# A change to a kernel

A Trainium2 kernel in Tile. Each change is traced through the code before it is run; then its result is given, and at the end why.

## The inputs

From the reference program:

~~~python
D_MODEL = 1024
BATCH = 1
SEQ = 256
DEPTH = 2
MIX_W = D_MODEL // 4
N_BRANCH = 4
CHUNK = 64
EPS = 1e-6
ROPE_BASE = 10000.0
CONV_K = 4
RET_HEADS = 4
RET_DK = MIX_W // RET_HEADS
RET_DV = MIX_W // RET_HEADS
SSD_HEADS = 4
SSD_P = MIX_W // SSD_HEADS
SSD_N = 128
SSD_GROUPS = 2
SSD_CONV_CH = MIX_W + 2 * SSD_GROUPS * SSD_N
GLA_HEADS = 4
GLA_DK = MIX_W // (2 * GLA_HEADS)
GLA_DV = MIX_W // GLA_HEADS
GLA_RANK = 16
GLA_TAU = 16.0
ML_HEADS = 4
ML_DK = MIX_W // ML_HEADS
ML_DV = MIX_W // ML_HEADS
D_FF = 2816
N_EXPERTS = 8
TOP_K = 2
EXPERT_FF = 2816
IN_SIZES = (
    MIX_W, MIX_W, MIX_W, MIX_W,
    MIX_W, SSD_CONV_CH, SSD_HEADS,
    GLA_HEADS * GLA_DK, GLA_HEADS * GLA_DK, MIX_W, MIX_W, GLA_RANK,
    2 * MIX_W, MIX_W, MIX_W, ML_HEADS, ML_HEADS,
    N_BRANCH * D_MODEL,
)
IN_COLS = sum(IN_SIZES)
MIX_WIDTH = D_MODEL
ATTN_WIDTH = MIX_WIDTH // 2
POOL_WIDTH = MIX_WIDTH - ATTN_WIDTH
HEAD_DIM = 64
N_HEADS = ATTN_WIDTH // HEAD_DIM
N_KV_HEADS = 2
def setup_inputs(seed=0):
    out = dict(first_inputs(seed))
    for name, value in second_inputs(seed + 1).items():
        if name != "x":
            out[name + "_2"] = value
    return out
def setup_inputs(seed=0):
    import zlib
    import numpy as np
    out = dict(_drawn_inputs(seed))
    spreads = {}
    factors = {'ret_norm_g': 7.205,
     'ssd_conv_b': 3.326,
     'ssd_norm_g': 4.197,
     'gla_b_alpha': 3.688,
     'gla_norm_g': 4.197,
     'ml_conv_b': 4.495,
     'ml_b_i': 64.0,
     'ml_norm_g': 8.0,
     'ffn_norm_g': 2.792,
     'b_in_2': 4.612,
     'g_pre_mix_2': 3.868,
     'g_post_mix_2': 4.072,
     'g_pre_ffn_2': 3.47,
     'g_post_ffn_2': 4.366}
    for name, (base, spread) in spreads.items():
        noise = np.random.default_rng([zlib.crc32(name.encode()), seed]).standard_normal(out[name].shape)
        drawn = base * np.exp(spread * noise) if base else spread * noise
        out[name] = jnp.asarray(drawn.astype(out[name].dtype))
    for name, factor in factors.items():
        out[name] = (out[name] * factor).astype(out[name].dtype)
    return out
~~~

## The kernel

This version passes the check below. Parts that the changes do not touch are left out, as marked.

~~~python
import math
import numpy as np
import concourse.bass as bass
import concourse.tile as tile
from concourse import mybir
F32 = mybir.dt.float32
F32R = mybir.dt.float32r
I32 = mybir.dt.int32
U32 = mybir.dt.uint32
AF = mybir.ActivationFunctionType
ALU = mybir.AluOpType
PSUM = bass.MemoryType.PSUM
AX = mybir.AxisListType
P = 128
T = 256
D = 1024
KD = D // P
# ... lines 18 to 36 left out
    def add(self, name, n):
        self.at[name] = (self.n, n)
        self.n += n
# ... lines 40 to 70 left out
def constants():
# ... lines 72 to 78 left out
    inv = (np.float32(10000.0) ** (-np.arange(32, dtype=np.float32) / np.float32(32))).astype(np.float32)
    ang = (np.arange(T, dtype=np.float32)[None, :] * inv[i % 32][:, None]).astype(np.float64)
# ... lines 81 to 128 left out
def host_arrays(i):
# ... lines 130 to 134 left out
    par, par2 = (np.zeros((P, q.n), np.float32) for q in (PAR, PAR2))
# ... lines 136 to 140 left out
    for l in range(2):
# ... lines 142 to 151 left out
        put(f"sbias{l}", i["ssd_dt_bias"][l], slice(SD_ROW, SD_ROW + 4))
        put(f"sbias{l}", i["ml_b_i"][l], slice(SI_ROW, SI_ROW + 4))
        put(f"sbias{l}", i["ml_b_f"][l], slice(SF_ROW, SF_ROW + 4))
        put(f"alog{l}", i["ssd_a_log"][l], slice(SD_ROW, SD_ROW + 4))
        put(f"walpha{l}", i["gla_w_alpha"][l], slice(GA_ROW, GA_ROW + 16))
# ... lines 157 to 167 left out
    out["par"], out["par2"] = par, par2
    out["cst"], out["cst2"], out["decay"], out["ident"] = constants()
    out["x"] = i["x"][0].T.reshape(KD, P, T).transpose(1, 0, 2).reshape(P, KD * T)
    out["cbc"] = np.broadcast_to(i["c_2"].reshape(1, D), (P, D))
    out["pos"] = np.broadcast_to(i["positions_2"].reshape(1, T), (P, T))
    def kcols(w, width=256):
        return w.reshape(KD, P, -1, width).transpose(2, 1, 0, 3).reshape(-1, P, KD * width)
    def krows(w, nk=2):
        return w.reshape(-1, nk, P, D).transpose(0, 2, 1, 3).reshape(-1, P, nk * D)
    for l in range(2):
# ... lines 178 to 180 left out
        small = np.zeros((D, P), np.float32)
        for n, r in (("sdt", SD_ROW), ("mi", SI_ROW), ("mf", SF_ROW), ("ga", GA_ROW)):
            small[:, r:r + _OFF[n][1]] = c(n)
        parts = [np.concatenate([small if q == "small" else c(q) for q in n.split("|")], 1) for n in WIN_ORDER if n != "gk"]
# ... lines 185 to 206 left out
class Prog:
# ... lines 208 to 211 left out
    def tile(self, pool, shape, tag, dt=F32, bufs=None):
        self.n += 1
        return pool.tile(list(shape), dt, tag=tag, name=f"{tag}_{self.n}", bufs=bufs)
    def w(self, shape, tag, dt=F32, bufs=2):
        return self.tile(self.work, shape, tag, dt, bufs)
    def par(self, name, j=0, n=1, rows=slice(0, P)):
        lay, t = (PAR, self.par_t) if name in PAR.at else (PAR2, self.par2_t)
        o = lay.at[name][0] + j
        return t[rows, o:o + n]
# ... lines 221 to 223 left out
    def cst2(self, name):
        o, n = CST2.at[name]
        return self.cst2_t[:, o - self.cst2_o:o - self.cst2_o + n]
    def after(self, later, earlier):
        self.tc.add_manual_dep(later.ins, earlier.ins.name,
# ... lines 229 to 231 left out
    def group(self, name):
# ... lines 233 to 238 left out
        if self.loaded is not None and not self.tabled:
            self.after(p, self.loaded)
        self.loaded, self.tabled = p, []
    def act(self, out, in_, func, **kw):
        i = self.nc.scalar.activation(out, in_, func, **kw)
        if func not in (AF.Copy, AF.Identity, AF.Square, AF.Abs):
            self.after(i, self.loaded)
            self.tabled.append(i)
        return i
    def wait(self, *ins, late=False):
        if late:
            for i in ins:
                for u in self.settled:
                    if i.ins.engine == u.ins.engine:
                        self.after(i, u)
        elif self.holds:
            n, urgent = self.holds[0]
            for i in ins:
                for u in urgent:
                    if i.ins.engine == u.ins.engine:
                        self.after(i, u)
            self.holds[0] = (n - 1, urgent)
            if n == 1:
                self.holds.pop(0)
    def in_order(self):
        return self.tc.manual_schedule(engines={self.nc.vector.engine, self.nc.scalar.engine})
    def stt(self, out, a, s, b, op0, op1):
        return self.nc.vector.scalar_tensor_tensor(out, a, s, b, op0, op1)
    def mul(self, out, a, b):
        return self.nc.vector.tensor_tensor(out, a, b, ALU.mult)
    def add(self, out, a, b):
        return self.nc.vector.tensor_tensor(out, a, b, ALU.add)
    def sub(self, out, a, b):
        return self.nc.vector.tensor_tensor(out, a, b, ALU.subtract)
    def split(self, hi, lo, src):
        return self.nc.scalar.copy(hi, src), self.sub(lo, src, hi.bitcast(F32))
# ... lines 275 to 280 left out
    def ps(self, tag):
        return self.tile(self.psum, [P, 512], tag, bufs=self.banks[tag])
    def slot(self, tag, n, dt=F32, where=None):
        base, more = self.BASE[tag], self.more.get(tag, 0)
        if where is None:
# ... lines 286 to 291 left out
    def chunk(self, src, n=2048, where=None, cuts=1, spare=None):
        raw = self.slot("raw", 2048, where=where)
        for j in range(0, n, n // cuts):
            self.nc.sync.dma_start(raw[:, j:j + n // cuts], src[:, j:j + n // cuts])
        out = []
        for j in range(0, n, 1024):
            if spare is not None:
                for c in range(j, j + 1024, 512):
                    hi, lo = spare(), spare()
                    self.split(hi, lo, raw[:, c:c + 512])
                    out.append((hi, lo))
# ... lines 303 to 310 stand in the diff
        self.first = [self.chunk(q, where="base", cuts=cuts) for q in self.next]
    def kmajor(self, halves, width):
        out = []
        for hi, lo in halves:
            h, l = (t.rearrange("p (k c) -> p k c", c=width) for t in (hi, lo))
            out += [(h[:, k], l[:, k]) for k in range(hi.shape[-1] // width)]
        return out
    def wmode(self, ps, ws, xh, xl, ncol=2, start=True, stop=True):
        for k, (wh, wl) in enumerate(ws):
            for c in range(ncol):
                cs = slice(c * P, (c + 1) * P)
                self.mm3(ps[:, c * T:(c + 1) * T], wh[:, cs], wl[:, cs], xh[:, k], xl[:, k],
                         start and k == 0 and c == 0, stop and k == len(ws) - 1)
    def tmode(self, ps, ws, xh, xl):
        for k, (wh, wl) in enumerate(ws):
            for b in range(2):
                ts = slice(b * P, (b + 1) * P)
                self.mm3(ps[:, b * T:(b + 1) * T], xh[:, k, ts], xl[:, k, ts], wh, wl, k == 0 and b == 0, k == len(ws) - 1)
    def small(self, shape, tag, bufs=2):
        return self.tile(self.pers, shape, tag, F32, bufs)
    def square_sums(self, n, scale=None, tag="mm", add=None):
        s = self.small([P, 512], "sqs")
        ps = self.ps(tag)
        m = self.nc.tensor.matmul
        def put(i, pair):
            sq = s if i == 0 else self.small([P, 2, T], "xg", 3).rearrange("p k t -> p (k t)")
            for c in range(1 if scale is None else 2):
                cs = slice(0, 512) if scale is None else slice(c * T, c * T + T)
                self.act(sq[:, cs], pair[:, cs], AF.Square, **({} if scale is None else {"scale": scale(2 * i + c)}))
            if 0 < i < n - 1:
                (add or self.nc.gpsimd.tensor_tensor)(s, s, sq, ALU.add)
            if i == n - 2:
                for c in range(2):
                    m(ps[:, :T], self.ones, s[:, c * T:c * T + T], start=c == 0, stop=False)
            if i == n - 1:
                for c in range(2):
                    self.summed = m(ps[:, :T], self.ones, sq[:, c * T:c * T + T], start=False, stop=c == 1)
            return ps[:, :T]
        return put
    def rsqrt(self, ms, scale, eps=None):
        r = self.w([P, 512], "t2", bufs=self.TB) if ms.shape[-1] == 512 else self.small([P, T], "rstd")
        self.act(r, ms, AF.Ln, scale=scale, bias=self.eps)
        self.act(r, r, AF.Exp, scale=-0.5)
# ... lines 354 to 358 left out
    def begin(self, g, shift=None, fin=None, alias=False):
        nc = self.nc
        W = T if shift is None else T + 2
        if alias:
            hi, lo = ([self.w([P, 512], t, F32, n).bitcast(F32R).rearrange("p (k t) -> p k t", k=2) for _ in range(4)]
                      for t, n in (("gate", self.GT), ("m2", 4)))
        else:
            hi, lo = ([self.w([P, 2, W], t, F32R, 4) for _ in range(4)] for t in ("unh", "unl"))
        if shift is not None:
            for dp in range(4):
                sv = shift[:, 2 * dp:2 * dp + 2][:, :, None].to_broadcast([P, 2, 2])
                nc.scalar.copy(hi[dp][:, :, T:], sv)
                self.sub(lo[dp][:, :, T:], sv, hi[dp][:, :, T:].bitcast(F32))
        self.un = g, shift, hi, lo
        out = [self.places(("sm", "sm"), W) for _ in range(2)]
        first = [self.kmajor(q, 256) for q in self.first]
        stat = self.square_sums(4)
        stat2 = None if fin is None else self.square_sums(4, fin)
        with self.in_order():
            self.tail(0)
            for k in range(KD):
                dp, j = divmod(k, 2)
                h, l = hi[dp][:, j, :T], lo[dp][:, j, :T]
                i = self.act(h, self.x[:, k], AF.Copy, scale=g(k))
                if k < KD - 1:
                    self.tail(k + 1)
                self.holds = [(self.HOLD, (i, self.stt(l, self.x[:, k], g(k), h.bitcast(F32), ALU.mult, ALU.subtract)))]
                if j:
                    ms = stat(dp, self.pair(dp))
                    ms2 = None if fin is None else stat2(dp, self.pair(dp))
        r = r1 = self.rsqrt(ms, 1.0 / D)
        if fin is not None:
            r = self.small([P, T], "rstd")
            t = self.small([P, T], "hf", 1)
            self.mul(t, ms2, r1)
            self.mul(t, t, r1)
            self.act(t, t, AF.Ln, scale=1.0 / D, bias=self.eps)
            self.act(t, t, AF.Exp, scale=-0.5)
            self.mul(r, t, r1)
        for k in range(KD):
            for q in range(2):
                for i in self.raw_step(out[q], first[q], k):
                    if k == KD - 1:
                        self.after(i, self.summed)
# ... lines 403 to 409 stand in the diff
        if W == T:
            ps = self.ps(tags[0])
            return [ps[:, c * T:c * T + T] for c in range(2)]
        return [self.ps(t)[:, :W] for t in tags]
    def raw_step(self, out, ws, k):
        g, shift, hi, lo = self.un
        wh, wl = ws[k]
        dp, j = divmod(k, 2)
        return [self.mm3(out[c], wh[:, c * P:c * P + P], wl[:, c * P:c * P + P], hi[dp][:, j], lo[dp][:, j],
                         k == 0 and (c == 0 or shift is not None), k == KD - 1) for c in range(2)]
    def raw(self, chunk, *tags):
        out = self.places(tags, T if self.un[1] is None else T + 2)
        ws = self.kmajor(chunk, 256)
        for k in range(KD):
            self.raw_step(out, ws, k)
        return out
    def settle(self, r, urgent=None):
        g, shift = self.un[:2]
        hh = self.tile(self.pers, [P, KD, T], "hh", F32R, 1)
        hl = self.tile(self.pers, [P, KD, T], "hl", F32R, 1)
        hs = []
        def scaled(dp):
# ... lines 432 to 438 stand in the diff
                if dp < 3:
                    scaled(dp + 1)
                ks = slice(2 * dp, 2 * dp + 2)
                if shift is not None:
                    for j in range(2):
                        self.act(hs[dp][:, j], hs[dp][:, j], AF.Identity, bias=shift[:, 2 * dp + j:2 * dp + j + 1])
                i, j = self.split(hh[:, ks], hl[:, ks], hs[dp])
        self.settled = (i, j)
        if urgent is not None:
            self.holds.append((2, urgent))
        self.holds.append((6, (i, j)))
        self.tabled.append(i)
        return hh, hl
    def rstd_of(self, pieces, scale):
        ps = self.ps("sm")
        for n, x in enumerate(pieces):
            sq = self.small([P, 2, T], "xg", 3).rearrange("p k t -> p (k t)")
            self.act(sq[:, :T], x, AF.Square)
            self.nc.tensor.matmul(ps[:, :T], self.ones, sq[:, :T], start=n == 0, stop=n == len(pieces) - 1)
        return self.rsqrt(ps[:, :T], scale)
    def conv(self, ps, wname, bname, j0, pad, r=None):
        y = self.w([P, 2, T], "u", bufs=self.UB)
        if r is None:
            v = ps.rearrange("p (c t) -> p c t", c=2)
            self.nc.scalar.copy(pad[:, :, 3:], v)
        else:
            v = pad[:, :, 3:]
            for c in range(2):
                self.mul(v[:, c], ps[c], r)
        for c in range(2):
# ... lines 469 to 475 stand in the diff
        r, t = slice(64 * (h % 2), 64 * (h % 2) + 64), h // 2
        m = self.nc.tensor.matmul
        m(ps[:, 0:256], k[r, t, 0:128], q[r, t, :], start=True, stop=True)
        m(ps[:, 256:384], k[r, t, 128:256], q[r, t, 128:256], start=True, stop=True)
    def values(self, po, h, v, s, tile=None, vs=None):
        t, r = (h // 2, slice(64 * (h % 2), 64 * (h % 2) + 64)) if tile is None else tile
        vs = slice(64 * h, 64 * h + 64) if vs is None else vs
        m = self.nc.tensor.matmul
        m(po[r, t * T:(t + 1) * T], v[:, 0, vs], s[:, 0:256], start=t == 0, stop=False, skip_group_check=True)
        m(po[r, t * T + 128:(t + 1) * T], v[:, 1, vs], s[:, 256:384], start=False, stop=True, skip_group_check=True)
    def row(self, src, r, ps):
        self.nc.tensor.matmul(ps, self.ident[:, r:r + 1].to_broadcast([P, P]), src, start=True, stop=True)
    def seg(self, rows, r, colT, h):
        ps = self.ps("sm")
# ... lines 490 to 492 left out
        for b in range(2):
            self.stt(c[:, b], ps[:, b * P:(b + 1) * P], colT[:, b, r + h:r + h + 1], self.cst("cmask"), ALU.add, ALU.min)
        self.act(e.rearrange("p (b i) -> p b i", b=3)[:, 0::2], c, AF.Exp)
        self.act(e[:, 128:256], ps[:, 128:256], AF.Exp, bias=colT[:, 2, r + h:r + h + 1])
        return e
    def headnorm(self, o, g, gate, extra=None):
# ... lines 499 to 501 left out
        ps = self.ps("sm")
        nc.tensor.matmul(ps, self.cst("bones"), sq, start=True, stop=True)
        if extra is None:
            r = self.rsqrt(ps, 1.0 / 64)
        else:
            ms = self.w([P, 512], "t2", bufs=self.TB)
            self.stt(ms, ps, 1.0 / 64, extra, ALU.mult, ALU.add)
            r = self.w([P, 512], "t2", bufs=self.TB)
            self.act(r, ms, AF.Ln)
            self.act(r, r, AF.Exp, scale=-0.5)
        y = self.w([P, 512], "t2", bufs=self.TB)
        for t in range(2):
            c = slice(t * T, (t + 1) * T)
            self.stt(y[:, c], o[:, c], g(t), r[:, c], ALU.mult, ALU.mult)
        if gate is not None:
            self.mul(y, y, gate.rearrange("p c t -> p (c t)"))
        return y
    def ysplit(self, y):
        yh = self.w([P, 2, T], "yh", F32R, bufs=2)
        yl = self.w([P, 2, T], "yl", F32R, bufs=2)
        self.split(yh.rearrange("p c t -> p (c t)"), yl.rearrange("p c t -> p (c t)"), y)
        return yh, yl
    def gla(self, sm, gq, gk, l):
        nc = self.nc
        ps = self.ps("sm")
        nc.tensor.matmul(ps[:, :T], self.par(f"walpha{l}", 0, 128, slice(GA_ROW, GA_ROW + 16)), sm[GA_ROW:GA_ROW + 16, :],
# ... lines 528 to 530 left out
        b = self.par(f"glab{l}")
        nc.vector.tensor_scalar(z, ps[:, :T], b, 0.0, ALU.add, ALU.min)
        self.act(az, ps[:, :T], AF.Abs, bias=b)
        self.act(az, az, AF.Exp, scale=-1.0)
        self.act(az, az, AF.Ln, bias=1.0)
        self.sub(z, z, az)
        nc.vector.tensor_scalar(z, z, 1.0 / 16.0, None, ALU.mult)
        g = self.w([P, T], "glag", bufs=1)
        for b in range(2):
            c = slice(b * P, (b + 1) * P)
            nc.vector.tensor_tensor_scan(g[:, c], self.ones, z[:, c], 0.0, ALU.mult, ALU.add)
        qm = self.w([P, 4, T], "qm", bufs=1)
        for h in range(4):
            nc.vector.tensor_scalar(qm[:, h], gq, self.cst("hm")[:, h:h + 1], None, ALU.mult)
# ... lines 545 to 547 left out
        self.act(e[:, :P], g[:, :P], AF.Exp, scale=-1.0, bias=g[:, P - 1:P])
        self.act(e[:, P:], g[:, P:], AF.Exp)
        kt = self.w([P, T], "g1", bufs=self.GB)
        self.mul(kt[:, :P], gk[:, :P], e[:, :P])
        qt = self.w([P, 4, P], "m2", bufs=4)
        self.mul(qt, qm[:, :, P:], e[:, None, P:].to_broadcast([P, 4, P]))
        ps = self.ps("sm")
# ... lines 555 to 557 left out
        for n, lv in enumerate(LEVELS):
# ... lines 559 to 561 left out
            self.sub(d.rearrange("p (n r) -> p n r", n=nb), g.rearrange("p (n r) -> p n r", n=nb),
                     gv[:, :, 0, lv - 1:lv].to_broadcast([P, nb, 2 * lv]))
            self.act(dv[:, :, 0], dv[:, :, 0], AF.Exp, scale=-1.0)
            self.act(dv[:, :, 1], dv[:, :, 1], AF.Exp)
            kt = self.gk_t[n % 2]
            self.mul(kt.rearrange("p (n w s) -> p n w s", w=2, s=lv)[:, :, 0], gk.rearrange("p (n w s) -> p n w s", w=2, s=lv)[:, :, 0],
                     dv[:, :, 0])
            qt = self.w([P, 2, 4, 64], "m2", bufs=4)
            ps = self.ps("sm")
            pv = ps.rearrange("p (b h i) -> p b h i", b=2, h=4)
            for b in range(2):
                c = slice(b * P, (b + 1) * P)
# ... lines 574 to 576 left out
                self.mul(qt[:, b].rearrange("p h (n s) -> p h n s", s=lv), qv, ev[:, None].to_broadcast([P, 4, nh, lv]))
                nc.tensor.matmul(pv[:, b], kt[:, c], qt[:, b], start=True, stop=True)
            for b in range(2):
                sv = s[:, :, 256 * b:256 * b + 128].rearrange("p h (n w s) -> p h n w s", w=2, s=lv)[:, :, :, 1]
                mk = lm[:, n].bitcast(U32).rearrange("p (n s) -> p n s", s=lv)
                nc.vector.copy_predicated(sv, mk[:, None].to_broadcast([P, 4, nh, lv]),
                                          pv[:, b].rearrange("p h (n s) -> p h n s", s=lv))
        idm = self.ident.bitcast(U32)
        for b in range(2):
            ps = self.ps("sm")
            c = slice(b * P, (b + 1) * P)
            nc.tensor.matmul(ps, gk[:, c], qm[:, :, c], start=True, stop=True)
            nc.vector.copy_predicated(s[:, :, 256 * b:256 * b + 128], idm[:, None].to_broadcast([P, 4, P]),
                                      ps.rearrange("p (h i) -> p h i", h=4))
        return s
    def mixers(self, l):
# ... lines 593 to 595 left out
        r, pss = self.begin(lambda k: self.par("mixg" + g, k), alias=True)
# ... lines 597 to 601 left out
        def wps(n):
            ps = self.ps("mm")
            self.wmode(ps, self.kmajor(chunk(n), 256), hh, hl)
# ... lines 605 to 609 left out
        pss += [self.raw(chunk(n), "mm") for n in ("sx", "sb")]
        hh, hl = self.settle(r)
        self.group("silu")
        mq = self.conv(pss[0], "mconvw" + g, "mconvb" + g, 0, self.pad[0], r)
        mk = self.conv(pss[1], "mconvw" + g, "mconvb" + g, 2, self.pad[1], r)
        sx = self.conv(pss[2], "sconvw" + g, "sconvb" + g, 0, self.pad[0], r)
        sb = self.conv(pss[3], "sconvw" + g, "sconvb" + g, 2, self.pad[1], r)
        sc = self.conv(wps("sc"), "sconvw" + g, "sconvb" + g, 4, self.pad[0])
# ... lines 618 to 621 left out
        ps = wps("small|gq")
        sm, gq, gk = self.w([P, T], "sml", bufs=1), self.w([P, T], "gqs", bufs=1), self.w([P, T], "gks", bufs=1)
# ... lines 624 to 626 left out
        bias = self.par("sbias" + g)
        nc.scalar.copy(sm, ps[:, :T])
        self.act(z, ps[:, :T], AF.Identity, bias=bias)
        self.act(az, ps[:, :T], AF.Abs, bias=bias)
        e = self.w([P, T], "g1", bufs=self.GB)
        self.act(e, az, AF.Exp, scale=-1.0)
# ... lines 633 to 636 left out
        self.stt(u, u, -1.0, e, ALU.add, ALU.subtract)
        self.act(e, ln, AF.Exp, scale=-1.0)
# ... lines 639 to 657 left out
        pt = self.ps("sm")
# ... lines 659 to 672 left out
        self.act(em, em, AF.Exp, scale=-2.0)
# ... lines 674 to 676 left out
        psk = self.ps("mm")
# ... lines 678 to 681 left out
        psv = self.ps("mm")
        self.tmode(psv, self.kmajor(chunk("gv"), 256), hh, hl)
        nc.scalar.copy(flat(gv), psv)
        po = self.ps("sm")
# ... lines 686 to 689 left out
        psv = self.ps("mm")
# ... lines 691 to 695 left out
            ps = self.ps("sm")
            self.scores(h, mk, mq, ps)
            self.stt(s[:, h], ps[:, :384], 0.125, e, ALU.mult, ALU.mult)
        po, pd, pe = self.ps("sm"), self.ps("sm"), self.ps("sm")
# ... lines 700 to 712 left out
        pt = self.ps("sm")
# ... lines 714 to 719 left out
            ps = self.ps("sm")
# ... lines 721 to 726 left out
        po = self.ps("sm")
# ... lines 728 to 742 left out
            p2 = self.ps("sm")
# ... lines 744 to 751 left out
        psv = self.ps("mm")
# ... lines 753 to 758 left out
            ps = self.ps("sm")
# ... lines 760 to 762 left out
        po = self.ps("sm")
# ... lines 764 to 770 left out
            ps = self.ps("mm")
# ... lines 772 to 815 left out
        for dp in range(4):
# ... lines 817 to 827 left out
        for dp in range(4):
            pss.append(self.ps("mm"))
# ... lines 830 to 841 left out
    def ffn(self, w1, w3, w2, begun, shifted=False, filler=0):
# ... lines 843 to 851 left out
                    acc.append(self.ps("mm"))
                self.wmode(acc[dp], [(a[:, dp * 256:dp * 256 + 256], b[:, dp * 256:dp * 256 + 256]) for a, b in ws], gh, gl,
                           start=f == 0, stop=f == nfp - 1)
        before = None
        for f in range(nfp):
            if f == 1:
                out = [self.raw(self.chunk(w[f]), *t) for w, t in ((w1, ("mm", "mm")), (w3, ("mm", "sm")))]
                hh, hl = self.settle(r, urgent)
# ... lines 860 to 871 left out
                    ps = self.ps("sm")
# ... lines 873 to 875 left out
            if f < 2 and shifted:
                for c in range(2):
                    uc = u[:, c * T:c * T + T]
# ... lines 879 to 885 left out
            urgent = self.split(gh.rearrange("p c t -> p (c t)"), gl.rearrange("p c t -> p (c t)"), u)
# ... lines 887 to 889 left out
            if f == 1:
                self.wait(self.act(self.cact, self.cact, AF.Silu), late=True)
# ... lines 892 to 920 left out
        ps = self.ps("sm")
# ... lines 922 to 949 left out
    def gather(self, sel, rank, rg, iota, meanwhile=None):
# ... lines 951 to 960 left out
                ps = self.ps("sm")
# ... lines 962 to 970 left out
        pt = self.ps("sm")
# ... lines 972 to 975 left out
        st = self.small([P, T], "rstd").bitcast(F32R)
# ... lines 977 to 982 left out
    def up(self, cx, f, w1, w3, where=None, here=None):
        xh, xl, _, sc = cx
# ... lines 985 to 987 left out
        for n, w in enumerate((w1, w3)):
            ps = self.ps("mm")
            for j in range(2 if f < 5 else 1):
                ws = self.kmajor(here[j] if here is not None and n == 0 else self.chunk(w(2 * f + j), where=where), width)
                for k, (a, b) in enumerate(ws):
                    kk = 4 * j + k
                    self.mm3(ps[:, :width], xh[:, kk], xl[:, kk], a, b, kk == 0, kk == KD - 1)
            pp.append(ps)
        rs = sc[:, 0:1]
        self.act(u[:, :width], pp[0][:, :width], AF.Silu, scale=rs)
        self.stt(u[:, :width], pp[1][:, :width], rs, u[:, :width], ALU.mult, ALU.mult)
        return u, gh
    def down(self, py, f, u, w2, where=None):
# ... lines 1001 to 1004 left out
        pt = self.ps("sm")
# ... lines 1006 to 1008 left out
        self.split(gh[:, :width], gl[:, :width], pt[:, :width])
        for j in range(nk // 2):
            ws = self.kmajor(self.chunk(w2(2 * f + j), where=where), 1024)
            for k, (a, b) in enumerate(ws):
                c = slice((2 * j + k) * P, (2 * j + k + 1) * P)
                for n in range(2):
                    ns = slice(512 * n, 512 * n + 512)
                    self.mm3(py[n], gh[:, c], gl[:, c], a[:, ns], b[:, ns], f == 0 and j == 0 and k == 0,
                             f == 5 and j == nk // 2 - 1 and k == 1)
    def gated(self, cx, py):
        gate = cx[3][:, 1:2]
        h, l = (self.w([P, D], n, F32R, 1) for n in ("myh", "myl"))
        for n in range(2):
            c = slice(512 * n, 512 * n + 512)
            self.act(h[:, c], py[n], AF.Copy, scale=gate)
            self.stt(l[:, c], py[n], gate, h[:, c].bitcast(F32), ALU.mult, ALU.subtract)
        return h, l
    def scatter(self, cx, ys):
        for dp in range(4):
            ps = self.ps("mm")
# ... lines 1029 to 1033 left out
    def tokens(self, dp):
        nc = self.nc
        m = nc.tensor.matmul
        if dp == 0:
            self.group("nle")
            self.hth, self.htl = (self.tile(self.pers, [P, KD, T], n, F32R, 1).rearrange("p (b k) t -> p b (k t)", b=2)
                                  for n in ("hh", "hl"))
            self.logits = self.ps("sm")
            self.squares = self.small([P, 512], "sqs").rearrange("p (j t) -> p j t", j=2)
            self.wr = self.small([P, KD, NE], "wr", 1)
            self.mul(self.wr, self.par("router", 0, KD * NE).rearrange("p (k e) -> p k e", k=KD),
                     self.par("ffng1", 0, KD)[:, :, None].to_broadcast([P, KD, NE]))
        if dp == 3:
            self.sums = self.ps("sm")
        for j in range(2):
            self.tail(2 * dp + j)
        hf = self.small([P, 2, T], "xg", 3)
        pt = self.ps("sm")
        for j in range(2):
            k = 2 * dp + j
            self.act(hf[:, j], self.x[:, k], AF.Copy, scale=self.par("ffng1", k))
            for b in range(2):
                m(self.logits[:, b * NE:(b + 1) * NE], self.x[:, k, b * P:b * P + P], self.wr[:, k], start=k == 0 and b == 0,
                  stop=k == KD - 1, skip_group_check=True)
# ... lines 1058 to 1060 left out
        sq = self.squares if dp == 0 else self.small([P, 2, T], "xg", 3)
        self.act(sq.rearrange("p j t -> p (j t)"), self.pair(dp), AF.Square)
        if dp in (1, 2):
            nc.gpsimd.tensor_tensor(self.squares, self.squares, sq, ALU.add)
        if dp == 3:
            for b in range(2):
                for n, t in enumerate((self.squares, sq)):
                    for j in range(2):
                        m(self.sums[:, b:b + 1], t[:, j, b * P:b * P + P], self.ones[:, 0:1],
                                        start=b == 0 and n == 0 and j == 0, stop=n == 1 and j == 1, skip_group_check=True)
        sort = lambda: self.split(*(t[:, :, dp * 2 * P:(dp + 1) * 2 * P] for t in (self.hth, self.htl)),
# ... lines 1072 to 1075 left out
    def moe(self):
# ... lines 1077 to 1080 left out
        iota = self.cst2("iota")
        most = self.w([P, 1], "most", I32, 1)
        def meanwhile():
            self.act(rg[:, :, 0], self.sums[:, :2], AF.Ln, scale=1.0 / D, bias=self.eps)
            self.act(rg[:, :, 0], rg[:, :, 0], AF.Exp, scale=-0.5)
# ... lines 1086 to 1090 left out
        def w(name, e):
            return lambda j: self.a[name][11 * e + j]
        before, late, cx = None, None, tokens(0, meanwhile)
        for e in range(NE):
            py = None
            for f in range(6):
                u = self.up(cx, f, w("moe1", e), w("moe3", e), here=self.first if e == 0 and f == 0 else None)
                if f == 4:
                    follow = None if e == NE - 1 else tokens(e + 1)
                if late is not None:
                    self.scatter(*late)
                    late = None
                if before is not None:
                    self.down(*before[:4])
                    if before[1] == 5:
                        late = before[4], self.gated(before[4], before[0])
                if f == 0:
                    py = [self.ps("sm") for _ in range(2)]
                before = (py, f, u, w("moe2", e), cx)
            if e == 0:
                packed = self.w([P, NE, 8], "packed", bufs=1)
                for n, t in enumerate((sel, rank, rg[:, :, 0:1].to_broadcast([P, 2, NE]), rg[:, :, 1:])):
# ... lines 1113 to 1117 left out
        self.ahead()
        self.down(*before[:4], where="more")
        self.scatter(before[4], self.gated(before[4], before[0]))
        with self.tc.If(nc.values_load(most[0:1, 0:1], min_val=0, max_val=T) > CAP):
            with self.tc.For_i(0, NE, 1) as e:
                mine = self.w([P, 4, 2, 1], "mine", bufs=1)
                nc.sync.dma_start(mine.rearrange("p n b o -> p (n b o)"), lists[bass.ds(e, 1)].rearrange("e p c -> p (e c)"))
                w1, w3, w2 = (lambda j, w=w: self.a[w][bass.ds(e * 11 + j, 1)].rearrange("e p c -> p (e c)")
                              for w in ("moe1", "moe3", "moe2"))
                cx = self.gather(mine[:, 0], mine[:, 1], lambda b: mine[:, 2:4, b, 0], iota[:, CAP:2 * CAP])
                py = [self.ps("sm") for _ in range(2)]
                for f in range(6):
                    u = self.up(cx, f, w1, w3, where="more")
                    self.down(py, f, u, w2, where="more")
                self.scatter(cx, self.gated(cx, py))
        self.tail = lambda k: None
    def rotary_tables(self):
        nc = self.nc
# ... lines 1136 to 1147 stand in the diff
                    part = math.ldexp(math.floor(math.ldexp(math.frexp(rest)[0], 11)), math.frexp(rest)[1] - 11)
# ... lines 1149 to 1162 stand in the diff
        nc = self.nc
        for _ in range(n):
            l, m = divmod(self.step, 48)
            self.step += 1
            t = self.w([P, D], "ada", bufs=3) if raw is None else raw()
            nc.sync.dma_start(t, self.a[f"ada{l}"][m])
            j = self.w([P, D], "junk", mybir.dt.bfloat16, 1) if junk is None else junk()
            self.wait(nc.vector.tensor_tensor_reduce(j, t, self.cact, 1.0, self.par("adab", self.step - 1), ALU.mult, ALU.add,
                                                     self.mod[l][:, m:m + 1]), late=True)
    def post(self, acc, g, gate):
        gg = self.small([P, 8], "gg")
        self.mul(gg, g, gate)
        put = self.square_sums(4, tag="sm", add=self.nc.vector.tensor_tensor)
        for dp in range(4):
            ms = put(dp, acc[dp])
        r = self.rsqrt(ms, 1.0 / D)
        def tail(k):
            t = self.w([P, 512], "t2", bufs=self.TB)[:, :T]
            self.stt(t, self.half(acc, k), gg[:, k:k + 1], r, ALU.mult, ALU.mult)
            self.add(self.x[:, k], self.x[:, k], t)
        self.tail = tail
    def gain(self, g, scale):
        gs = self.w([P, 8], "gs", bufs=2)
        self.stt(gs, scale, 1.0, g, ALU.add, ALU.mult)
        return gs
    def attention(self, l, mod, cos, sin):
# ... lines 1189 to 1192 left out
        gs = self.gain(self.par("gprem" + g, 0, 8), mod[:, 8:16])
        fin = None
        if l == 0:
            fin = lambda k: self.par("fing", k)
            self.mul(gs, gs, self.par("fing", 0, 8))
        shift = mod[:, 0:8]
        r, out, *final = self.begin(lambda k: gs[:, k:k + 1], shift, fin)
        win = self.a[f"win2{l}"]
        bin_ = self.par("bin" + g, 0, 10)
        qk = self.w([P, 6, T], "qk", bufs=1)
        bias = self.w([P, 10], "bias", bufs=1)
        def evac(ps, j, dst):
# ... lines 1205 to 1226 stand in the diff
            nc.tensor.transpose(ps[:, b * P:(b + 1) * P], qk[:, 5, b * P:(b + 1) * P], self.ident)
        nc.scalar.copy(v.rearrange("p b c -> p (b c)"), ps[:, :T])
        heads = [h for t in range(4) for h in (t, t + 4)]
        mx, sm = self.w([P, 8, 2], "mx", bufs=1), self.w([P, 8, 2], "smx", bufs=1)
        es = self.w([P, 8, 2], "es", bufs=1)
        pr = self.w([P, 8, 384], "pr", bufs=1)
        wm = self.cst2("wmask")
        sk = self.par("sinks" + g, 0, 8)
        blocks = ((0, slice(0, 128)), (1, slice(128, 384)))
        def softmax(n):
            for h in heads[2 * n:2 * n + 2]:
                t, rows = h % 4, slice(64 * (h // 4), 64 * (h // 4) + 64)
                ps = self.ps("sm")
                m(ps[:, :128], qk[rows, t, :128], qk[rows, 4, :128], start=True, stop=True)
                m(ps[:, 128:384], qk[rows, t, 128:], qk[rows, 4, :], start=True, stop=True)
# ... lines 1242 to 1255 stand in the diff
            for h in heads[4 * j:4 * j + 4]:
                pt = self.ps("sm")
                for q in range(3):
                    nc.tensor.transpose(pt[:, q * P:(q + 1) * P], pr[:, h, q * P:(q + 1) * P], self.ident)
                s = self.w([P, 384], "s2", bufs=3)
                nc.scalar.copy(s, pt[:, :384])
                kv = h // 4
# ... lines 1263 to 1291 stand in the diff
                m(ps[:, :T], pw[:, q], up[:, q], start=True, stop=True)
                sc = self.par("pscale" + g, q)
                self.act(mh[:, q], ps[:, :T], AF.Copy, scale=sc)
                self.stt(ml[:, q], ps[:, :T], sc, mh[:, q].bitcast(F32), ALU.mult, ALU.subtract)
        acc = []
        def out_chunk(j, where=None):
            ws = self.kmajor(self.chunk(self.a[f"wout2{l}"][j], where=where), D)
            if j == 3:
                self.ahead()
            k = slice(2 * j, 2 * j + 2)
            for dp in range(4):
                if j == 0:
                    acc.append(self.ps("mm"))
# ... lines 1305 to 1318 stand in the diff
        out_chunk(1)
        out_chunk(2, "more")
        out_chunk(3, "more")
        self.post(acc, self.par("gpostm" + g, 0, 8), mod[:, 16:24])
    def ffn2(self, l, mod, filler):
        g = f"2{l}"
        self.group("nle")
        gs = self.gain(self.par("gpref" + g, 0, 8), mod[:, 32:40])
        begun = self.begin(lambda k: gs[:, k:k + 1], mod[:, 24:32])
        self.group("silu")
        acc = self.ffn(self.a[f"wg2{l}"], self.a[f"wu2{l}"], self.a[f"wd2{l}"], begun, True, filler)
        self.group("nle")
        self.post(acc, self.par("gpostf" + g, 0, 8), mod[:, 40:48])
    HOLD = 4
    UB, TB, GB, SB, GT, YB = 11, 4, 6, 2, 6, 2
    ADA = (12, 28, 12, 36, 8)
    BASE = {"raw": 3, "wh": 4, "wl": 4}
    def run(self):
        from contextlib import ExitStack
        tc, nc = self.tc, self.nc
        with ExitStack() as ctx:
            def pool(name, **kw):
                return ctx.enter_context(tc.tile_pool(name=name, bufs=1, **kw))
            self.pers, self.ring, self.psum = pool("pers"), pool("ring"), pool("psum", space=PSUM)
# ... lines 1343 to 1359 stand in the diff
            nc.vector.memset(self.eps, EPS)
            self.mod = [self.tile(self.pers, [P, 48], f"mod{l}") for l in range(2)]
            self.tail = lambda k: None
            self.step = 0
            phases = (
                (self.mix0, {}, ("ffn1", 0), ("ffn3", 0)),
                (self.ff0, {"raw": 3, "wh": 3, "wl": 3}, ("win1", 0), ("win1", 1)),
                (self.mix1, {}, ("moe1", 0), ("moe1", 1)),
                (self.moe1, {"raw": 5, "wh": 3, "wl": 3}, ("win20", 2), ("win20", 0)),
                (self.att0, {"raw": 2, "wh": 3, "wl": 3}, ("wg20", 0), ("wu20", 0)),
                (self.ffb0, {"raw": 3, "wh": 4, "wl": 4}, ("win21", 2), ("win21", 0)),
                (self.att1, {"raw": 2, "wh": 3, "wl": 3}, ("wg21", 0), ("wu21", 0)),
                (self.ffb1, {"raw": 3, "wh": 4, "wl": 4}),
            )
            for n, (phase, self.more, *follow) in enumerate(phases):
                self.next = [a[name][j] for name, j in follow]
                self.turn = {"raw": 2}
                if self.more:
                    self.turn.update({"wh": 4, "wl": 4})
                with tc.tile_pool(name=f"work{n}", bufs=1, reuse_waits="tile") as self.work:
                    done = phase()
                    if done is not None:
# ... lines 1382 to 1390 left out
    def load_cst2(self, a, b):
        self.cst2_o, self.cst2_t = a, self.w([P, b - a], "cst2", bufs=1)
        self.nc.sync.dma_start(self.cst2_t, self.a["cst2"][:, a:b])
    def mix(self, l):
        nc = self.nc
        self.cst_t = self.load("cst", CST.n, "cst")
        self.pad = [self.w([P, 2, T + 3], f"pad{j}", bufs=1) for j in range(2)]
        for t in self.pad:
# ... lines 1399 to 1404 left out
        self.ones_v = self.ones.rearrange("p (b c) -> p b c", b=2)
# ... lines 1406 to 1417 left out
    def moe1(self):
        self.load_cst2(CST2.at["inv"][0], CST2.n)
# ... lines 1420 to 1422 left out
    def att(self, l):
        self.load_cst2(0, CST2.at["inv"][0])
# ... lines 1425 to 1445 left out
def kernel(**inputs):
# ... lines 1447 to 1453 left out
    out = nc.dram_tensor("out_0_dram", [P, KD, T], F32, kind="ExternalOutput").ap()
# ... lines 1455 to 1457 left out
    y = np.asarray(r.results[0]["out_0_dram"]).reshape(P, KD, T)
    return np.ascontiguousarray(y.transpose(2, 1, 0).reshape(1, T, D))
~~~

## The check

Each version is built for the chip and then run in the instruction-level simulator with its race detector on. The run must end, and the outputs must be finite and agree with the reference within bounds. A version can fail by a data race, a semaphore race, a deadlock, NaN or inf, wrong values, a read of memory that it has not written, or a refusal by the build. The simulator fills memory that was never written with NaN and refuses most reads of bytes that still belong to an earlier tile. Tile gives a tile its slot at its first write; tiles of one tag take their slots in the order in which the code first writes them, while other ready work may be reordered; a deadlock over slots is found when the kernel is built.

## Change 1, to the kernel above

~~~diff
--- before.py
+++ after.py
@@ -303,8 +303,10 @@
                 continue
             hi = self.slot("wh", 1024, F32R, where)
             lo = self.slot("wl", 1024, F32R, where)
-            ins = self.split(hi, lo, raw[:, j:j + 1024])
-            self.wait(*ins)
+            w = min(1024, n // cuts)
+            for c in range(0, 1024, w):
+                ins = self.split(hi[:, c:c + w], lo[:, c:c + w], raw[:, j + c:j + c + w])
+                self.wait(*ins)
             out.append((hi, lo))
         return out
     def ahead(self, cuts=1):
@@ -403,7 +405,7 @@
         if fin is not None:
             def final():
                 for k in range(KD):
-                    self.stt(self.x[:, k], self.x[:, k], fin(k), r1, ALU.mult, ALU.mult)
+                    nc.gpsimd.scalar_tensor_tensor(self.x[:, k], self.x[:, k], fin(k), r1, ALU.mult, ALU.mult)
             return r, out, final
         return r, out
     def places(self, tags, W):
@@ -432,7 +434,7 @@
             hs.append(self.small([P, 2, T], "xg", 3))
             for j in range(2):
                 k = 2 * dp + j
-                self.stt(hs[dp][:, j], self.x[:, k], g(k), r, ALU.mult, ALU.mult)
+                (self.nc.vector if shift is not None or urgent is not None else self.nc.gpsimd).scalar_tensor_tensor(hs[dp][:, j], self.x[:, k], g(k), r, ALU.mult, ALU.mult)
         with self.in_order():
             scaled(0)
             for dp in range(4):
@@ -469,7 +471,9 @@
             self.act(y[:, c], v[:, c], AF.Identity, scale=self.par(wname, (j0 + c) * 4 + 3), bias=self.par(bname, j0 + c))
         for c in range(2):
             for j in range(3):
-                self.stt(y[:, c], pad[:, c, j:j + T], self.par(wname, (j0 + c) * 4 + j), y[:, c], ALU.mult, ALU.add)
+                i = self.stt(y[:, c], pad[:, c, j:j + T], self.par(wname, (j0 + c) * 4 + j), y[:, c], ALU.mult, ALU.add)
+                if r is not None and c + j == 0:
+                    self.wait(i, late=True)
         self.act(y, y, AF.Silu)
         return y
     def scores(self, h, k, q, ps):
@@ -1136,12 +1140,12 @@
         q = self.w([P, 4, T], "myl", bufs=1)
         ang, k, t, pi = q[:, 0], q[:, 1], q[:, 2], q[:, 3].bitcast(I32)
         nc.sync.dma_start(pi, self.a["pos"])
-        nc.vector.tensor_copy(ang, pi)
-        nc.vector.tensor_scalar(ang, ang, self.cst2("inv"), None, ALU.mult)
+        nc.gpsimd.tensor_copy(ang, pi)
+        nc.gpsimd.tensor_scalar(ang, ang, self.cst2("inv"), None, ALU.mult)
         magic = 1.5 * 2.0 ** 23
         for step in (2048.0, 1.0):
-            nc.vector.tensor_scalar(k, ang, 1.0 / (2.0 * math.pi * step), magic, ALU.mult, ALU.add)
-            nc.vector.tensor_scalar(k, k, -magic, None, ALU.add)
+            nc.gpsimd.tensor_scalar(k, ang, 1.0 / (2.0 * math.pi * step), magic, ALU.mult, ALU.add)
+            nc.gpsimd.tensor_scalar(k, k, -magic, None, ALU.add)
             rest = 2.0 * math.pi * step
             for n in range(4):
                 if n < 3:
@@ -1149,14 +1153,14 @@
                 else:
                     part = rest
                 rest -= part
-                self.stt(ang, k, -part, ang, ALU.mult, ALU.add)
+                nc.gpsimd.scalar_tensor_tensor(ang, k, -part, ang, ALU.mult, ALU.add)
         cos, sin = self.tile(self.pers, [P, T], "cos2", bufs=1), self.tile(self.pers, [P, T], "sin2", bufs=1)
         lim = 3.1415925
-        nc.vector.tensor_scalar(t, ang, lim, -lim, ALU.min, ALU.max)
+        nc.gpsimd.tensor_scalar(t, ang, lim, -lim, ALU.min, ALU.max)
         self.act(sin, t, AF.Sin)
-        nc.vector.tensor_scalar(sin, sin, self.cst2("invs"), None, ALU.mult)
+        nc.gpsimd.tensor_scalar(sin, sin, self.cst2("invs"), None, ALU.mult)
         self.act(t, ang, AF.Abs)
-        nc.vector.tensor_scalar(t, t, -1.0, math.pi / 2, ALU.mult, ALU.add)
+        nc.gpsimd.tensor_scalar(t, t, -1.0, math.pi / 2, ALU.mult, ALU.add)
         self.act(cos, t, AF.Sin)
         return cos, sin
     def modulate(self, n, raw=None, junk=None):
@@ -1205,22 +1209,22 @@
             self.mul(dst, ps[:, :T], r)
             self.add(bias[:, j:j + 1], ps[:, T:T + 1], bin_[:, j:j + 1])
             nc.scalar.activation(dst, dst, AF.Identity, bias=bias[:, j:j + 1])
-        def rotate(c):
+        def rotate(c, eng=nc.vector):
             n = c.stop - c.start
             ps = self.ps("sm")
             m(ps[:, :n * T], self.cst2("perm2"), qk[:, c].rearrange("p n t -> p (n t)"), start=True, stop=True)
             t = self.w([P, 512], "t2", bufs=4)
             tv, pv = (q[:, :n * T].rearrange("p (n t) -> p n t", n=n) for q in (t, ps))
-            self.mul(qk[:, c], qk[:, c], cos[:, None].to_broadcast([P, n, T]))
+            eng.tensor_tensor(qk[:, c], qk[:, c], cos[:, None].to_broadcast([P, n, T]), ALU.mult)
             self.mul(tv, pv, sin[:, None].to_broadcast([P, n, T]))
-            self.add(qk[:, c], qk[:, c], tv)
+            eng.tensor_tensor(qk[:, c], qk[:, c], tv, ALU.add)
         for n, p in ((4, out[0][0]), (0, out[1][0]), (1, out[1][1]), (5, out[0][1])):
             evac(p, n, qk[:, n])
         rotate(slice(4, 5))
         rotate(slice(0, 2))
         for n, p in enumerate(self.raw(self.chunk(win[1]), "mm", "mm")):
             evac(p, 2 + n, qk[:, 2 + n])
-        rotate(slice(2, 4))
+        rotate(slice(2, 4), nc.gpsimd)
         v = self.w([P, 2, P], "v2", bufs=1)
         ps = self.ps("sm")
         for b in range(2):
@@ -1242,14 +1246,17 @@
                 for b, c in blocks:
                     nc.vector.tensor_tensor_reduce(pr[:, h, c], ps[:, c], wm[:, c], 0.125, sk[:, h:h + 1], ALU.add, ALU.max,
                                                    mx[:, h, b:b + 1])
-                nc.vector.tensor_scalar(mx[:, h], mx[:, h], -1.0, None, ALU.mult)
+            two = slice(n, None, 4)
+            nc.vector.tensor_scalar(mx[:, two], mx[:, two], -1.0, None, ALU.mult)
+            for h in heads[2 * n:2 * n + 2]:
                 for b, c in blocks:
                     self.act(pr[:, h, c], pr[:, h, c], AF.Exp, bias=mx[:, h, b:b + 1], accum_out=sm[:, h, b:b + 1])
                 self.act(es[:, h], mx[:, h], AF.Exp, bias=sk[:, h:h + 1])
-                self.add(es[:, h], es[:, h], sm[:, h])
-                nc.vector.reciprocal(es[:, h], es[:, h])
+            self.add(es[:, two], es[:, two], sm[:, two])
+            nc.vector.reciprocal(es[:, two], es[:, two])
+            for h in heads[2 * n:2 * n + 2]:
                 for b, c in blocks:
-                    nc.gpsimd.tensor_scalar(pr[:, h, c], pr[:, h, c], es[:, h, b:b + 1], None, ALU.mult)
+                    nc.vector.tensor_scalar(pr[:, h, c], pr[:, h, c], es[:, h, b:b + 1], None, ALU.mult)
         mh, ml = (self.tile(self.pers, [P, KD, T], n, F32R, 1) for n in ("hh", "hl"))
         def values(j):
             po = self.ps("sm")
@@ -1263,29 +1270,31 @@
                 self.values(po, h, v, s, (h % 2, slice(64 * kv, 64 * kv + 64)), slice(64 * kv, 64 * kv + 64))
             c = slice(4 + 2 * j, 6 + 2 * j)
             self.split(*(t[:, c].rearrange("p k t -> p (k t)") for t in (mh, ml)), po)
-        softmax(0)
         up = self.w([P, 4, T], "up", bufs=1)
         pw = self.w([P, 4, P], "pw", bufs=1)
         nc.sync.dma_start(pw.rearrange("p q d -> p (q d)"), self.a[f"poolw{l}"])
+        us = {}
         def pool(j):
-            ua, ub = self.w([P, 2, T + 16], "ua", bufs=2), self.w([P, 2, T + 16], "ub", bufs=2)
-            for t in (ua, ub):
+            us[j] = [self.w([P, 2, T + 16], q, bufs=n) for q, n in (("ua", 2), ("ub", 2), ("uc", 1))]
+            for t in us[j]:
                 nc.gpsimd.memset(t[:, :, :16], 0.0)
             for c, p in enumerate(self.raw(self.chunk(win[3 + j]), "mm", "mm")):
-                evac(p, 6 + 2 * j + c, ua[:, c, 16:])
-            nc.vector.tensor_copy(up[:, 2 * j:2 * j + 2], ua[:, :, 16:])
-            src, dst = ua, ub
+                evac(p, 6 + 2 * j + c, us[j][0][:, c, 16:])
+        def windows(j, eng):
+            u, *to = us[j]
+            src = u
             for q in range(2 * j + 2):
+                dst = to[q % 2]
                 w = 2 << q
                 d = w // 2
                 k = max(q - 2 * j, 0)
-                self.add(dst[:, k:, 16:], src[:, k:, 16:], src[:, k:, 16 - d:T + 16 - d])
+                eng.tensor_tensor(dst[:, k:, 16:], src[:, k:, 16:], src[:, k:, 16 - d:T + 16 - d], ALU.add)
                 if q >= 2 * j:
-                    self.stt(up[:, q, 16:], dst[:, k, 32:], 1.0 / w, up[:, q, 16:], ALU.mult, ALU.subtract)
+                    self.stt(up[:, q, 16:], dst[:, k, 32:], 1.0 / w, u[:, k, 32:], ALU.mult, ALU.subtract)
                     hd = self.w([P, 16], "hd", bufs=2)
                     self.mul(hd, dst[:, k, 16:32], self.cst2("rc")[:, 16 * q:16 * q + 16])
-                    self.sub(up[:, q, :16], hd, up[:, q, :16])
-                src, dst = dst, src
+                    self.sub(up[:, q, :16], hd, u[:, k, 16:32])
+                src = dst
         def project(j):
             for q in (2 * j, 2 * j + 1):
                 ps = self.ps("sm")
@@ -1305,14 +1314,17 @@
                 c = slice(dp * 256, dp * 256 + 256)
                 self.wmode(acc[dp], [(a[:, c], b[:, c]) for a, b in ws], mh[:, k], ml[:, k], start=j == 0, stop=j == 3)
         pool(0)
+        softmax(0)
+        windows(0, nc.gpsimd)
         softmax(1)
+        pool(1)
+        project(0)
         softmax(2)
-        pool(1)
+        windows(1, nc.gpsimd)
         softmax(3)
+        values(0)
         for f in final:
             f()
-        project(0)
-        values(0)
         out_chunk(0)
         project(1)
         values(1)
@@ -1343,17 +1355,21 @@
             self.banks, self.more, self.turn = {"mm": 4, "sm": 4}, {}, {}
             a = self.a
             self.x = self.tile(self.pers, [P, KD, T], "x")
+            self.ones = self.tile(self.pers, [P, P], "ones")
+            nc.vector.memset(self.ones, 1.0)
+            ps = self.ps("mm")
+            for _ in range(8):
+                nc.tensor.matmul(ps[:, :P], self.ones, self.ones, start=True, stop=True)
             self.par_t = self.tile(self.pers, [P, PAR.n], "par")
             nc.sync.dma_start(self.pair(0), a["x"][:, :512])
-            nc.sync.dma_start(self.par_t, a["par"])
+            nc.sync.dma_start(self.par_t[:, :KD], a["par"][:, :KD])
             self.next = (a["win0"][0], a["win0"][1])
-            self.ahead(cuts=2)
+            self.ahead(cuts=4)
             for dp in range(1, 4):
                 nc.sync.dma_start(self.pair(dp), a["x"][:, dp * 512:dp * 512 + 512])
+            nc.sync.dma_start(self.par_t[:, KD:], a["par"][:, KD:])
             self.ident = self.tile(self.pers, [P, P], "ident")
             nc.sync.dma_start(self.ident, a["ident"])
-            self.ones = self.tile(self.pers, [P, P], "ones")
-            nc.vector.memset(self.ones, 1.0)
             self.par2_t = self.tile(self.pers, [P, PAR2.n], "par2")
             nc.sync.dma_start(self.par2_t, a["par2"])
             self.eps = self.tile(self.pers, [P, 1], "eps")
~~~

### Trace

1. Hunks, in order.
- `chunk`: splits run in pieces of `w`. Touches tags raw/wh/wl and `holds`.
- `final`: the in-place scaling of `x` goes to GpSimd.
- `settle`: the scaling of `hs` (tag xg) goes to GpSimd when `shift` and `urgent` are both None.
- `conv`: the first stt gets a late wait.
- Rotary tables: arithmetic goes to GpSimd.
- `rotate`: takes an engine.
- `softmax`: pairs of heads share the small ops, and the normalising moves to Vector.
- `pool`: cut into `pool` and `windows`, with a new tag uc, bufs 1.
- The attention calls are reordered.
- Start of `run`: `ones` moves up, eight matmuls go into an mm bank, `par` loads in two DMAs, and `ahead` gets cuts=4.

2. `chunk`. For cuts=4 and n=2048, the DMAs cover 0:512, 512:1024, 1024:1536 and 1536:2048. `w = min(1024, 512)` = 512. At j=0, c=0 and 512 read raw 0:512 and 512:1024. At j=1024 they read 1024:1536 and 1536:2048. Each hi/lo tile of 1024 is filled. For cuts=1, n=2048 or 1024 gives w=1024, so there is one split and one `wait` as before, and the counts in `holds` (6, 2, HOLD) are spent at the old rate. Could cuts=4 spend them twice as fast? That call is the first in `run`, before any `begin` or `settle` appends a hold. The list's initial value is in left-out lines, but the old code also called `wait` there.

3. `final` on GpSimd. The operands are `self.x[:, k]`, `fin(k)` (a column of par) and `r1`, a tile from tag rstd in pers. All are SBUF, so the ban on GpSimd touching PSUM does not bite. Is `r1` alive? Tag rstd has 2 bufs: `r1` takes one and the final `r` the other. The next rstd tile in the printed attention code is in `post`, after `f()`. The read of `r1` precedes the new first write in program order, so the release has its accessor. `x` is next read and written in the tail of `post`, ordered by Tile across engines. No read of x stands between the old and new positions of `f()` in the printed lines.

4. Does GpSimd take `scalar_tensor_tensor`? The Trainium skill does not list it for or against that engine. It does say that ordinary elementwise work runs there on each core's own 16 partitions ("GPSIMD Engine Reference"). The operands are fp32, with a [P,1] or immediate scalar. This stays a residual risk of refusal, with no line for it.

5. `settle`. `mixers` calls `settle(r)` with shift None and urgent None, so GpSimd writes `hs[dp][:, j]` from x, g(k) and r, all SBUF. It sits inside `in_order()`, which names only Vector and Scalar. The Scalar copy in `split` reads hs after it, a tracked RAW. Slots of xg: scaled(0), (1) and (2) fill three. scaled(3) is issued in iteration dp=2 after split(0) and split(1) in the code, and needs the slot of hs[0], whose readers stand earlier. There is no cycle. In `ffn`, urgent comes from the f=0 split and is not None, so Vector remains.

6. `conv`. `c + j == 0` is true only for the first stt. `settled` = (scalar copy, vector sub), and i is on Vector, so one edge runs from the sub to this stt. Could `settle` need something that this conv frees? `settle(r)` stands before all four convs with r. Its inputs are x, r, xg, hh and hl, none written or freed by conv. The edge points forward in program order, so no cycle forms. sc is called without r, so it has no edge.

7. Rotary tables. q is an SBUF tile, with ang, k, t and pi in separate planes. `tensor_copy` turns int32 to fp32 from a plane loaded by DMA. The magic rounding needs fp32 steps: product, then add of 1.5·2^23, then subtract in a second instruction. The skill puts GpSimd's ordinary elementwise path in fp32. `sin` is written by Scalar, then scaled by GpSimd in place; `t` alternates similarly, all by tracked dependencies. The same partitions are read as were written, so the hazard between Q7 cores is not met.

8. `rotate(slice(2, 4), nc.gpsimd)`. GpSimd multiplies qk by cos (SBUF) and adds `tv` (tag t2, SBUF). The product reading `pv` in PSUM stays in `self.mul` on Vector, so the GpSimd/PSUM rule is respected.

9. `softmax`. heads = [0,4,1,5,2,6,3,7]. For n=0 the heads are 0,4 and `slice(0,None,4)` gives 0,4; n=3 gives 3,7 both ways. mx[:, two] is [P,2,2]. Both heads' mx are written by the reduces before the negation. The Exps then use the negated mx and write sm and es for both heads, before add and reciprocal. The final multiply reads es per head and block. Values match the old form.

10. Windows, j=0. u is 272 wide. q=0: dst=ub, d=1, src=u, reading 16:272 and 15:271. q=1: dst=uc, d=2, k=1, src=ub, reading 14:270 of plane 1. j=1: q=0 ub from u; q=1 uc from ub, d=2; q=2 ub from uc, d=4, k=0, up[2]; q=3 uc from ub, d=8, k=1, up[3]. Are all halos written? `for t in us[j]` memsets columns 0:16 of all three. u is never overwritten, so `u[:, k, 32:]` (240) and `u[:, k, 16:32]` (16) replace the old copy in `up`: plane k = q-2j equals the old index 2j+c. `up` is fully written as :16 and 16:.

11. Slots of uc, with one buf. pool(0) writes uc0 and windows(0) is its last user. pool(1) first writes uc1 after `windows(0, nc.gpsimd)` in the code, so the release can happen. ua and ub have two each. Growth is 2·272·4 = 2176 bytes per partition; the total cannot be formed from the printed lines.

12. Order. project(0) follows windows(0) and reads up[0:2]. values(0) needs heads 0,4,1,5, ready after softmax(1). out_chunk(0) reads planes 0:2, from project(0). project(1) follows windows(1), and values(1) follows softmax(3). win[3], win[4] and the wout chunks keep their order. hh/hl are first written in project(0); the raw steps use the work tiles of `un`, not hh.

13. Start of `run`. `ones` is memset before the matmuls. ps[:, :P] is one bank, each matmul has start and stop, all are on TensorE in order, and nothing reads it. `ones` is still written before its other readers. par columns :8 and 8: together cover PAR.n. A reader of either part depends on the DMA that writes it.

14. No fault follows from the printed lines. The riskiest new access is the reuse of the single uc slot with its halo. `windows(0, nc.gpsimd)` standing before `pool(1)`, and the memset over `us[j]`, close it. What remains is refusal over GpSimd's `scalar_tensor_tensor` or the extra 2176 bytes. The forecast is a pass.

Verdict before the run: it passes the check (chance of passing: 82 in 100).

### Result

The version was refused by the build.

~~~text
ValueError: I-407: Engine Pool is invalid for TensorScalarPtr instruction. Must be DVE. A scalar_tensor_tensor runs only on the Vector engine (DVE), and the compiler refuses the program. Use nc.vector.scalar_tensor_tensor
  line 1422, in mix: self.mixers(l)
  line 615, in mixers: hh, hl = self.settle(r)
  line 439, in settle: scaled(0)
  line 437, in scaled: (self.nc.vector if shift is not None or urgent is not None else self.nc.gpsimd).scalar_tensor_tensor(hs[dp][:, j], self.x[:, k], g(k), r, ALU.mult, ALU.mult)
~~~

## Trying a fix

Step 4 left this refusal open as a risk. I-407 says that `scalar_tensor_tensor` runs only on the Vector engine. In `mixers`, `settle(r)` has `shift` and `urgent` both None, so the changed line in `scaled` selects `self.nc.gpsimd`, and `scaled(0)` is refused at its first call. The change makes the same slip in `final` and in the rotary reduction. A repair has to keep all three on GpSimd with forms that engine takes: the kernel that passed already issued `nc.gpsimd.tensor_scalar` with a [P,1] scalar, and `nc.gpsimd.tensor_tensor`. Each fused operation therefore becomes those two, in the same arithmetic order; the rotary product needs a scratch plane, and `t` is still unused there.

~~~diff
--- before.py
+++ after.py
@@ -406,5 +406,6 @@
             def final():
                 for k in range(KD):
-                    nc.gpsimd.scalar_tensor_tensor(self.x[:, k], self.x[:, k], fin(k), r1, ALU.mult, ALU.mult)
+                    nc.gpsimd.tensor_scalar(self.x[:, k], self.x[:, k], fin(k), None, ALU.mult)
+                    nc.gpsimd.tensor_tensor(self.x[:, k], self.x[:, k], r1, ALU.mult)
             return r, out, final
         return r, out
@@ -435,5 +436,9 @@
             for j in range(2):
                 k = 2 * dp + j
-                (self.nc.vector if shift is not None or urgent is not None else self.nc.gpsimd).scalar_tensor_tensor(hs[dp][:, j], self.x[:, k], g(k), r, ALU.mult, ALU.mult)
+                if shift is not None or urgent is not None:
+                    self.stt(hs[dp][:, j], self.x[:, k], g(k), r, ALU.mult, ALU.mult)
+                else:
+                    self.nc.gpsimd.tensor_scalar(hs[dp][:, j], self.x[:, k], g(k), None, ALU.mult)
+                    self.nc.gpsimd.tensor_tensor(hs[dp][:, j], hs[dp][:, j], r, ALU.mult)
         with self.in_order():
             scaled(0)
@@ -1154,5 +1159,6 @@
                     part = rest
                 rest -= part
-                nc.gpsimd.scalar_tensor_tensor(ang, k, -part, ang, ALU.mult, ALU.add)
+                nc.gpsimd.tensor_scalar(t, k, -part, None, ALU.mult)
+                nc.gpsimd.tensor_tensor(ang, t, ang, ALU.add)
         cos, sin = self.tile(self.pers, [P, T], "cos2", bufs=1), self.tile(self.pers, [P, T], "sin2", bufs=1)
         lim = 3.1415925
~~~

No printed `scalar_tensor_tensor` is left on GpSimd. Each pair keeps the order of the fused operations, multiplying by the gain and then by the rstd, or forming the product and then adding `ang`, so the values should agree. No tile is added, and `t` is overwritten by the clamp only after the reduction. The intermediates stay on their own partitions. The refusal came early in the build, so the space for `uc` and slot order under the new calls remain untested; these keep the forecast below certainty. Chance of passing: 80 in 100.

The patched version passed the check.

The pass confirms that all three GpSimd pairs build, and that the `uc` space and slots that the forecast left untested hold; the patched version was not run on a chip. The patch cures the fault for the check: the refused opcode is gone from GpSimd and the patch adds no ordering edge by hand. The three operations stay on GpSimd, at the price of two instructions per fused one. Keeping them there was a choice, not a need: returning all three to `self.stt` would also have met I-407, but would have taken those hunks back. No hunk was tested alone.

## Why change 1 failed

The message itself supplies the rule: `scalar_tensor_tensor` runs only on the Vector engine, and the message names no condition on its operands or dependencies. Before the change these lines were protected by the wrapper: `settle`, `final` and the rotary reduction all called `self.stt`, which returns `self.nc.vector.scalar_tensor_tensor`. The change bypassed it in all three; the first build named only `settle`, where it stopped.

On a chip. The build refuses this version, so no program exists and nothing reaches a chip.

The trace in hindsight. Step 4 asked the deciding question, "Does GpSimd take `scalar_tensor_tensor`?", and left it as "a residual risk of refusal". Elementwise work in general was allowed to stand for this particular opcode. In the printed code before the change every `scalar_tensor_tensor` goes through `stt`, on Vector, while GpSimd compute is given only `tensor_tensor`, `tensor_scalar` and `memset`. That pattern was a warning, though no proof; the rule itself is in the message.

Step 3 cleared `final` on memories, slots and order alone. Step 5 traced the right call and chose GpSimd correctly, but checked only memories, slots and edges. Step 7 covered the magic rounding and never visited `nc.gpsimd.scalar_tensor_tensor(ang, k, -part, ang, ALU.mult, ALU.add)`, a third instance.

Step 14 named this refusal as what remained and still forecast a pass. Its other doubt, the 2176 bytes of the `uc` tag, was not what the build reported, and the patched version passed with that tag unchanged.

To carry over. When a change moves an instruction to another engine, check that exact opcode against the engine before any dependency or slot: `scalar_tensor_tensor` is refused on GpSimd, while the patched version builds with `tensor_tensor` and `tensor_scalar` on GpSimd.
